# A change to a kernel

A Trainium2 kernel in Tile for eight cores. Each change is traced through the code before it is run; then its result is given, and at the end why.

## The inputs

From the reference program:

~~~python
D_MODEL = 2048
BATCH = 1
SEQ = 128
DEPTH = 1
DEC_BATCH = 1
DEC_SEQ = 512
PAST_LEN = 128
GRID_W = 64
D_MIX = D_MODEL
D_FOURIER = D_MIX // 4
N_FOURIER_GROUPS = 4
FOURIER_GROUP = D_FOURIER // N_FOURIER_GROUPS
D_DELTA = D_MIX - D_FOURIER
HEAD_DIM = 128
N_HEADS = D_DELTA // HEAD_DIM
N_DIR = 2
CONV_K = 3
CHUNK = 64
D_IN = 2 * D_FOURIER + 4 * D_DELTA + 2 * N_DIR * N_HEADS
EPS = 1e-6
kernel_name = "hybrid_fourier_gdn_diffusion_step"
_drawn_inputs = setup_float32
def setup_float32(seed: int = 0) -> dict:
    key = jax.random.key(0)
    ks = jax.random.split(key, 16)
    f32 = jnp.float32
    x_prompt = jax.random.normal(ks[0], (BATCH, SEQ, D_MODEL), f32)
    x_sample = jax.random.normal(ks[1], (DEC_BATCH, DEC_SEQ, D_MODEL), f32)
    state_ctx = 0.1 * jax.random.normal(
        ks[2], (DEC_BATCH, DEPTH, N_DIR, N_HEADS, HEAD_DIM, HEAD_DIM), f32)
    c = jax.random.normal(ks[3], (DEC_BATCH, D_MODEL), f32)
    c_ctx = jax.random.normal(ks[4], (D_MODEL,), f32)
    norm_w = 1.0 + 0.02 * jax.random.normal(ks[5], (DEPTH, D_MODEL), f32)
    w_mod = 0.5 * D_MODEL ** -0.5 * jax.random.normal(ks[6], (DEPTH, D_MODEL, 3 * D_MODEL), f32)
    b_mod = 0.02 * jax.random.normal(ks[7], (DEPTH, 3 * D_MODEL), f32)
    w_in = D_MODEL ** -0.5 * jax.random.normal(ks[8], (DEPTH, D_MODEL, D_IN), f32)
    conv_w = CONV_K ** -0.5 * jax.random.normal(ks[9], (DEPTH, CONV_K, 3 * D_DELTA), f32)
    a_log = jnp.log(jax.random.uniform(ks[10], (DEPTH, N_DIR, N_HEADS), f32, 1.0, 16.0))
    dt_bias = 0.5 * jax.random.normal(ks[11], (DEPTH, N_DIR, N_HEADS), f32)
    gnorm_w = 1.0 + 0.02 * jax.random.normal(ks[12], (DEPTH, HEAD_DIM), f32)
    w_out = D_MIX ** -0.5 * jax.random.normal(ks[13], (DEPTH, D_MIX, D_MODEL), f32)
    final_norm_w = 1.0 + 0.02 * jax.random.normal(ks[14], (D_MODEL,), f32)
    return {"x_prompt": x_prompt, "x_sample": x_sample, "state_ctx": state_ctx,
            "c": c, "c_ctx": c_ctx, "norm_w": norm_w, "w_mod": w_mod, "b_mod": b_mod,
            "w_in": w_in, "conv_w": conv_w, "a_log": a_log, "dt_bias": dt_bias,
            "gnorm_w": gnorm_w, "w_out": w_out, "final_norm_w": final_norm_w}
def setup_float32(seed=0):
    import zlib
    import numpy as np
    out = dict(_drawn_inputs(seed))
    spreads = {}
    factors = {'state_ctx': 8.0, 'gnorm_w': 8.0, 'final_norm_w': 2.785}
    for name, (base, spread) in spreads.items():
        noise = np.random.default_rng([zlib.crc32(name.encode()), seed]).standard_normal(out[name].shape)
        drawn = base * np.exp(spread * noise) if base else spread * noise
        out[name] = __import__('jax').numpy.asarray(drawn.astype(out[name].dtype))
    for name, factor in factors.items():
        out[name] = (out[name] * factor).astype(out[name].dtype)
    return out
def setup_inputs():
    return {k: jnp.asarray(v).astype(jnp.bfloat16) for k, v in setup_float32(0).items()}
~~~

## The kernel

This version passes the check below. Parts that the changes do not touch are left out, as marked.

~~~python
import numpy as np
import ml_dtypes
import concourse.bass as bass
from concourse import mybir
BF = mybir.dt.bfloat16
F32 = mybir.dt.float32
AL = mybir.AluOpType
ACTF = mybir.ActivationFunctionType
bf16 = ml_dtypes.bfloat16
D = 2048
KT = 16
TOK = 640
# ... lines 13 to 17 left out
def _tables():
# ... lines 19 to 23 left out
    blk32 = (i[:, None] // 32 == i[None, :] // 32) * 1.0
# ... lines 25 to 28 left out
    cols = [ident, ones, 128.0 * ones, tri[0], tri[1], -stri[0], -stri[1], blk32]
# ... lines 30 to 35 left out
    cols += [np.tile(compact(ident), (1, 10))]
# ... lines 37 to 49 left out
def kernel(tc, ins, outs):
    nc = tc.nc
    V, S, G, P, SY = nc.vector, nc.scalar, nc.gpsimd, nc.tensor, nc.sync
# ... lines 53 to 61 left out
    conv_w = ins["conv_w"][0]
    main_cm = tc.tile_pool(name="main", bufs=1)
    main = main_cm.__enter__()
    ps_cm = tc.tile_pool(name="ps", bufs=2, space=bass.MemoryType.PSUM)
    ps = ps_cm.__enter__()
    early_cm = tc.tile_pool(name="early", bufs=1)
    early = early_cm.__enter__()
    def work(shape, dt=F32):
        return ps.tile(shape, dt, name="w", tag="w", bufs=2)
    def twork(shape, dt=F32):
        return ps.tile(shape, dt, name="t", tag="t", bufs=3)
    def pwork(shape, dt=F32):
        return ps.tile(shape, dt, name="pp", tag="pp", bufs=2)
    def cyc(shape, dt=F32):
        ctr[0] += 1
        return (work, twork, pwork, twork, work, pwork, twork)[ctr[0] % 7](shape, dt)
    cin = early.tile([32, 128], BF, name="cin")
    SY.dma_start(out=cin[0:16, :], in_=ins["c_ctx"].rearrange("(k p) -> k p", p=128))
    SY.dma_start(out=cin[16:32, :], in_=ins["c"][0].rearrange("(k p) -> k p", p=128))
    sm = main.tile([128, small_np.shape[1]], BF, name="sm")
    SY.dma_start(out=sm[:, 0:384], in_=small_d[:, 0:384])
    nin = early.tile([16, 128], BF, name="nin")
    S.dma_start(out=nin[:], in_=ins["norm_w"][0].rearrange("(k p) -> k p", p=128))
    gwr = early.tile([1, 128], BF, name="gwr")
    S.dma_start(out=gwr[:], in_=ins["gnorm_w"][:, :])
    al = main.tile([128, 2, 2, 12], BF, name="al")
    S.dma_start(out=al[:, 0], in_=ins["a_log"][0:1].broadcast_to((128, 2, 12)))
    S.dma_start(out=al[:, 1], in_=ins["dt_bias"][0:1].broadcast_to((128, 2, 12)))
    pid = SY.partition_id()
    pidv = V.partition_id()
    j = pid % 4
    f = pid // 4
    jv = pidv % 4
    fv = pidv // 4
    wm = early.tile([128, KT, 2, 256], BF, name="wm")
# ... lines 97 to 102 stand in the diff
    SY.dma_start(out=bm[:], in_=ins["b_mod"].rearrange("o (t c) -> o t c", t=3)[:, :, bass.ds(pid * 256, 256)])
    for q in range(2):
        for t in range(2):
            SY.dma_start(out=wm[:, 8 * q:8 * q + 8, t, :], in_=wmv[:, 8 * q:8 * q + 8, t, bass.ds(pid * 256, 256)])
    winv = w_in.rearrange("(k p) c -> p k c", p=128)
    wab = main.tile([128, KT, 48], BF, name="wab")
    hA = j + f * 8
    colA = hA * 128
    colB = (j + 4) * 128
    wcol = {
        "qA": colA + 1024, "kA": colA + 2560, "vA": colA + 4096, "zA": colA + 5632,
        "kB": colB + 2560, "vB": colB + 4096,
        "qB": j * 128 + (1 - f) * 1536,
        "zB": j * 128 + 512 + (1 - f) * 5632,
    }
    wt = {}
    def load_w(n, after=None):
        wt[n] = main.tile([128, KT, 128], BF, name="w_" + n, tag="wt", bufs=5)
# ... lines 121 to 128 stand in the diff
    fwb = main.tile([128, 256], BF, name="fwb")
# ... lines 130 to 140 stand in the diff
        load_w("vB")
        SY.dma_start(out=s0[:, 0], in_=sctx[:, :, bass.ds(hA, 1), :].rearrange("d r h e -> d r (h e)"))
        SY.dma_start(out=s0[:, 1], in_=sctx[:, :, bass.ds(j + 4, 1), :].rearrange("d r h e -> d r (h e)"))
        SY.dma_start(out=fwb[:], in_=ins["final_norm_w"].rearrange("(o c) -> o c", o=1)[:, bass.ds(pid * 256, 256)].broadcast_to((128, 256)))
    def smc(i):
        return sm[:, 128 * i:128 * i + 128]
    ident, ones, ones128 = smc(0), smc(1), smc(2)
    tri = [smc(3), smc(4)]
    tri2 = sm[:, 384:640].rearrange("p (d c) -> p d c", d=2)
    stri2 = sm[:, 640:896].rearrange("p (d c) -> p d c", d=2)
    blk32 = smc(7).rearrange("p (o b c) -> p o b c", o=1, b=4)
    lmask = [sm[:, 1024 + 256 * k:1280 + 256 * k].rearrange("p (d c) -> p d c", d=2) for k in range(6)]
    cmask = sm[:, 2560:2624].rearrange("p (o x) -> p o x", o=1)
    idc = sm[:, 2624:2944]
    mb2 = sm[:, 2944:3200].rearrange("p (o x) -> p o x", o=1)
    epst = main.tile([128, 2], F32, name="epst")
    V.memset(epst[:, 0:1], EPS)
    V.memset(epst[:, 1:2], 128 * EPS)
# ... lines 159 to 169 stand in the diff
    V.tensor_tensor(sc[:], th0[:], cin[:], AL.mult)
    sT = main.tile([128, 2, KT], BF, name="sT")
    nwT = early.tile([128, KT], F32, name="nwT")
    gw = main.tile([128, 1], F32, name="gw")
    p1 = work([128, 32], BF)
    P.transpose(p1[:], sc[:], ident[0:32, 0:32])
    V.tensor_copy(sT[:], p1[:].rearrange("p (s k) -> p s k", s=2))
    p2 = work([128, 32], BF)
    P.transpose(p2[:, 0:16], nin[:], ident[0:16, 0:16])
    V.tensor_copy(nwT[:], p2[:, 0:16])
    p3 = work([128, 32], BF)
# ... lines 181 to 184 left out
    hT = main.tile([128, KT, TOK], BF, name="hT", tag="h20")
    dg = [early.tile([128, 128], BF, name="dg%d" % tt) for tt in range(5)]
    def xprep(tt):
        xj = early.tile([128, D], BF, name="xj", tag="xj", bufs=2)
        if tt in (1, 3):
            V.scalar_tensor_tensor(xj[:], x[:, tt, :], 1.0, x[:, tt, :], AL.mult, AL.mult, accum_out=xss[:, tt:tt + 1])
        else:
            S.activation(xj[:], x[:, tt, :], ACTF.Square, accum_out=xss[:, tt:tt + 1])
        rsqrt(xr[:, tt:tt + 1], xss[:, tt:tt + 1], 1.0 / D)
        V.tensor_scalar(dg[tt][:], ident, xr[:, tt:tt + 1], None, AL.mult)
    for tt in range(5):
        xprep(tt)
    pm = work([128, 4, 2])
# ... lines 198 to 206 left out
    with tc.collective(replica_groups=GR, shared_outs=[moda[:]], sems=1) as cc:
        (recv,) = cc.sems
        inc = cc.remote_dma_broadcast_einops(moda[:], modm[:], remote_sem=recv, repeat="R p f -> S p R f")
        cc.wait_inc(recv, inc, acquire=[moda[:]])
# ... lines 211 to 218 left out
    for k4 in range(0, KT, 4):
        pp4 = work([128, 4, 128])
        for k in range(k4, k4 + 4):
            pt = twork([128, 512])
# ... lines 223 to 235 left out
    mid_cm = tc.tile_pool(name="mid", bufs=1, reuse_waits="tile")
    mid = mid_cm.__enter__()
    scr_cm = tc.tile_pool(name="scr", bufs=2, reuse_waits="tile")
    scr = scr_cm.__enter__()
# ... lines 240 to 242 left out
    zs = mid.tile([128, 2, TOK], BF, name="zs")
    uT = mid.tile([128, TOK], BF, name="uT")
    Xt = [None, None]
    pps = {}
    def proj(n):
        pp = pwork([128, 512])
        pq = ps.tile([128, 128], F32, name="pq", tag="pq", bufs=1)
        for k in range(KT):
            P.matmul(pp[:], lhsT=wt[n][:, k, :], rhs=hT[:, k, 0:512], start=(k == 0), stop=(k == KT - 1))
            P.matmul(pq[:], lhsT=wt[n][:, k, :], rhs=hT[:, k, 512:640], start=(k == 0), stop=(k == KT - 1))
        pps[n] = pp, pq
    def post(n):
        s = 0 if n[1] == "A" else 1
        pp, pq = pps[n]
        if n[0] == "z":
            zx = scr.tile([128, 642], BF, name="zx", tag="y")
            V.tensor_copy(zx[:, 512:640], pq[:])
            S.copy(zx[:, 0:512], pp[:])
            th = scr.tile([128, 642], F32, name="th", tag="th", bufs=3)[:, 0:TOK]
            sigmoid(th[:], zx[:, 0:TOK])
            V.tensor_tensor(zs[:, s, :], zx[:, 0:TOK], th[:], AL.mult)
            return
        xp = scr.tile([128, 644], BF, name="xp")
        G.memset(xp[:, 0:1], 0.0)
        G.memset(xp[:, 513:515], 0.0)
        G.memset(xp[:, 643:644], 0.0)
        S.copy(xp[:, 515:643], pq[:])
        S.copy(xp[:, 1:513], pp[:])
        if n == "qB":
            G.tensor_copy(uT[:, 0:512], xp[:, 1:513])
            G.tensor_copy(uT[:, 512:640], xp[:, 515:643])
        ci = cidx[n]
        cv = scr.tile([128, 642], F32, name="cv", tag="cv", bufs=2)
# ... lines 276 to 294 stand in the diff
            S.activation(rl[:, 512:640], p2[:], ACTF.Ln, bias=epst[:, ep:ep + 1])
            rs = scr.tile([128, TOK], BF, name="rs", tag="rsb")
            S.activation(rs[:], rl[:], ACTF.Exp, scale=-0.5)
            dst = kq[s][:, 0 if n[0] == "k" else 1, :]
# ... lines 299 to 305 stand in the diff
        else:
            pt = work([128, 5, 128], BF)
            for t in range(5):
                off = 128 * t if t < 4 else 514
                P.transpose(pt[:, t, :], y[:, off:off + 128], ident)
            S.copy(vtm[s][:], pt[:])
    def expand(eng, out, in_, mask):
        n = in_.shape[1]
        eng.tensor_tensor(out, in_.rearrange("p n (o c) -> p n o c", o=1).broadcast_to((128, n, 4, 32)),
                          mask.broadcast_to((128, n, 4, 32)), AL.mult)
    UG = ((0, 4), (4, 4), (8, 2))
    work2 = twork
    def solve_units(s):
        for t0, nt in GROUPS:
            pk = twork([128, 2, 128])
            for t in range(nt):
                kc = kq[s][:, 0, 128 * (t0 + t):128 * (t0 + t) + 128]
                P.matmul(pk[:, t, :], lhsT=kc, rhs=kc, start=True, stop=True)
            uv = un[s][t0 // 2][:].rearrange("p (t d) c -> p t d c", d=2)
            V.tensor_tensor(uv, pk[:, 0:nt].rearrange("p t (o c) -> p t o c", o=1).broadcast_to((128, nt, 2, 128)), uv, AL.mult)
        ub = scr.tile([128, 10, 128], BF, name="ub", tag="ub", bufs=2)
        for i, (u0, nu) in enumerate(UG):
            V.tensor_tensor(ub[:, u0:u0 + nu], un[s][i][:], smc(7).rearrange("p (o c) -> p o c", o=1).broadcast_to((128, nu, 128)), AL.mult)
        return ub
    def solve(s):
        ub = solve_units(s)
        yield
        pG = twork([128, 320])
        P.matmul(pG[:], lhsT=ident, rhs=idc, start=True, stop=False)
        for u in range(10):
            P.matmul(pG[:, 32 * u:32 * u + 32], lhsT=ub[:, u, :], rhs=idc[:, 0:32], start=False, stop=(u == 9))
        Yc = scr.tile([128, 10, 32], BF, name="Yc", tag="Yc", bufs=3)
        V.tensor_tensor(Yc[:].rearrange("p (t d) c -> p t (d c)", d=2), pG[:].rearrange("p (t x) -> p t x", t=5),
                        cmask.broadcast_to((128, 5, 64)), AL.mult)
        Xc = scr.tile([128, 10, 32], BF, name="Xc", tag="Xc", bufs=3)
        V.transpose(Xc[:].rearrange("p n c -> p (n c)"), Yc[:].rearrange("p n c -> p (n c)"))
        for li in range(len(CLEVELS)):
            yield
            pG = twork([128, 10, 32])
            P.matmul(pG[:].rearrange("p n c -> p (n c)"), lhsT=ident, rhs=idc, start=True, stop=False)
            for u in range(10):
                P.matmul(pG[:, u, :], lhsT=ub[:, u, :], rhs=Yc[:, u, :], start=False, stop=(u == 9))
            Gb = scr.tile([128, 10, 4, 32], BF, name="Gb", tag="Gb", bufs=2)
            Gv = Gb[:].rearrange("p (t d) b c -> p d t b c", d=2)
            Gc = scr.tile([128, 10, 32], BF, name="Gc", tag="Gc", bufs=2)
            S.copy(Gc[:], pG[:])
            pv = Gc[:].rearrange("p (t d) c -> p d t c", d=2)
            for d in range(2):
                expand(V, Gv[:, d], pv[:, d], lmask[li][:, d:d + 1, :].rearrange("p o (b c) -> p o b c", b=4))
            pX = twork([128, 10, 32])
            for u in range(10):
                P.matmul(pX[:, u, :], lhsT=Gb[:, u].rearrange("p b c -> p (b c)"), rhs=Xc[:, u, :], start=True, stop=True)
            Xc = scr.tile([128, 10, 32], BF, name="Xc", tag="Xc", bufs=3)
            S.copy(Xc[:], pX[:])
# ... lines 360 to 416 stand in the diff
            pk = work([128, 2, 128])
# ... lines 418 to 424 stand in the diff
    vn = [mid.tile([128, 5, 2, 128], BF, name="vn%d" % s) for s in range(2)]
    St = [[[None] * 5 for _ in range(2)] for _ in range(2)]
    def cstep(s, d, t, prompt, want_state):
        idx = 5 * s + t
        pv = cyc([128, 128])
        P.matmul(pv[:], lhsT=Xt[s][:, t, d, :], rhs=vtm[s][:, t, :], start=True, stop=prompt)
        if not prompt:
            P.matmul(pv[:], lhsT=wT[s][t // 2][:, 2 * (t % 2) + d, :], rhs=St[s][d][t], start=False, stop=True)
        S.copy(vn[s][:, t, d, :], pv[:])
        if want_state:
            pS = cyc([128, 128])
            P.matmul(pS[:], lhsT=kd[s][:, 2 * t + d, :], rhs=vn[s][:, t, d, :], start=True, stop=True)
            if prompt:
                V.tensor_copy(sfin[:, s, d, :], pS[:])
            else:
                Sn = mid.tile([128, 128], BF, name="S_%d_%d_%d" % (s, d, t))
# ... lines 441 to 447 stand in the diff
        ts_ = OG[g]
        n = len(ts_)
        po = work([128, 2, n, 128])
        for s in range(2):
# ... lines 452 to 458 stand in the diff
                    P.matmul(po[:, s, i, :], lhsT=a, rhs=b, start=(q == 0), stop=(q == len(seq) - 1))
        pof = po[:].rearrange("p s i c -> p (s i c)")
        W = 256 * n
        sq = scr.tile([128, 642], BF, name="sq", tag="sq")
        S.activation(sq[:, 0:W], pof, ACTF.Square)
        p1 = twork([128, 512])
        P.matmul(p1[:, 0:W], lhsT=ones, rhs=sq[:, 0:W], start=True, stop=True)
        rs = scr.tile([128, TOK], F32, name="rs", tag="th", bufs=3)
        rsqrt(rs[:, 0:W], p1[:, 0:W], 1.0 / 128)
        tm = scr.tile([128, 642], BF, name="tm", tag="y")
        V.scalar_tensor_tensor(tm[:, 0:W], rs[:, 0:W], gw[:, 0:1], pof, AL.mult, AL.mult)
        yg = mid.tile([128, 2, n, 128], BF, name="yT%d" % g)
        t0 = ts_[0]
        st = (ts_[1] - ts_[0]) if n == 2 else 1
# ... lines 473 to 479 stand in the diff
    proj("kA")
    pab = work([128, 5, 48])
    for tt in range(5):
        for k in range(KT):
            P.matmul(pab[:, tt, :], lhsT=hT[:, k, 128 * tt:128 * tt + 128], rhs=wab[:, k, :], start=(k == 0), stop=(k == KT - 1))
    proj("kB")
# ... lines 486 to 492 stand in the diff
    alsel = main.tile([128, 2, 2, 2], F32, name="alsel")
    hs = [jv + fv * 8, jv + 4]
    for s in range(2):
        V.tensor_copy(ab[:, s], abt[:, :, :, bass.ds(hs[s], 1)].rearrange("p t x o -> p t (x o)"))
        V.tensor_copy(alsel[:, s], al[:, :, :, bass.ds(hs[s], 1)].rearrange("p t x o -> p t (x o)"))
    ea = main.tile([128, 2, 2], F32, name="ea")
    S.activation(ea[:], alsel[:, :, 0, :], ACTF.Exp)
    NU = 20
    ah = main.tile([128, 2, 5, 2], F32, name="ah")
    V.tensor_tensor(ah[:], ab[:, :, :, 0:2], alsel[:, :, 1, :].rearrange("p s (o d) -> p s o d", o=1).broadcast_to((128, 2, 5, 2)), AL.add)
    aab = main.tile([128, 2, 5, 2], F32, name="aab")
    V.scalar_tensor_tensor(aab[:], ah[:], -1.0, ah[:], AL.mult, AL.min)
    S.activation(aab[:], aab[:], ACTF.Exp)
    S.activation(aab[:], aab[:], ACTF.Ln, bias=1.0)
    V.scalar_tensor_tensor(aab[:], ah[:], 0.0, aab[:], AL.max, AL.add)
    la = main.tile([128, 2, 5, 2], F32, name="la")
    V.tensor_scalar(ea[:], ea[:], -1.0, None, AL.mult)
    V.tensor_tensor(la[:], aab[:], ea[:].rearrange("p s (o d) -> p s o d", o=1).broadcast_to((128, 2, 5, 2)), AL.mult)
# ... lines 511 to 516 left out
    S.activation(lnb[:], lnb[:], ACTF.Exp, scale=-1.0)
    S.activation(lnb[:], lnb[:], ACTF.Ln, bias=1.0)
    pgc = work([128, 2, 2, 10])
    for d in range(2):
        for g, lt in enumerate((tri[d], ones)):
            for i, lx in enumerate((lah, lal)):
                P.matmul(pgc[:, g, d, :], lhsT=lt, rhs=lx[:].rearrange("p s t d -> p (s t) d")[:, :, d], start=(i == 0), stop=(i == 1))
    ngc = main.tile([128, 2, 10], F32, name="ngc")
    V.tensor_scalar(ngc[:], pgc[:, 0], -1.0, None, AL.mult)
    neg = main.tile([128, 2, 10], F32, name="neg")
    S.activation(neg[:], pgc[:, 0], ACTF.Exp)
    V.tensor_scalar(neg[:], neg[:], -1.0, None, AL.mult)
    egl = main.tile([128, 2, 10], F32, name="egl")
    S.activation(egl[:], pgc[:, 1], ACTF.Exp)
# ... lines 531 to 533 left out
    V.tensor_tensor(kt_[:], ngb[:], pgc[:, 1], AL.add)
    S.activation(kt_[:], kt_[:], ACTF.Exp)
    decT = [main.tile([128, 5, 2, 128], BF, name="decT%d" % s, tag="dec%d" % s) for s in range(2)]
    eg = [main.tile([128, 4, 2, 128], BF, name="eg%d" % s, tag="eg%d" % s) for s in range(2)]
    un = [[main.tile([128, n, 128], BF, name="un%d_%d" % (s, i), tag="un%d_%d" % (s, i)) for i, n in enumerate((4, 4, 2))] for s in range(2)]
    GROUPS = ((0, 2), (2, 2), (4, 1))
    def decay(s):
        for t0, nt in GROUPS:
            pM = work([128, 2, 2, 128])
            P.matmul(pM[:, 0:nt].rearrange("p t d c -> p t (d c)"), lhsT=ident, rhs=mb2.broadcast_to((128, nt, 256)), start=True, stop=False)
            pG = work([128, 2, 2, 128]) if t0 < 4 else None
            for t in range(nt):
                for d in range(2):
                    for i, lx in enumerate((lah, lal)):
                        l = lx[:, s, t0 + t, d:d + 1].broadcast_to((128, 128))
                        P.matmul(pM[:, t, d, :], lhsT=l, rhs=tri[d], start=False, stop=(t == nt - 1 and d == 1 and i == 1))
                        if pG is not None:
                            P.matmul(pG[:, t, d, :], lhsT=l, rhs=tri[d], start=(i == 0), stop=(i == 1))
            for t in range(nt):
                for d in range(2):
                    u = 5 * s + t0 + t
                    S.activation(decT[s][:, t0 + t, d], pM[:, t, d], ACTF.Exp, bias=ngb[:, d, u:u + 1])
            V.tensor_tensor(un[s][t0 // 2][:].rearrange("p (t d) c -> p t d c", d=2), decT[s][:, t0:t0 + nt],
# ... lines 557 to 566 stand in the diff
    for r in range(8):
        rj, rf = r % 4, r // 4
        ra = 512 + 128 * (rj + 8 * rf)
        rb = 512 + 128 * (4 + rj) if rf == 0 else 128 * rj
        SY.dma_start(out=wo[:, 2 * r, :], in_=w_out[ra:ra + 128, bass.ds(pid * 256, 256)])
        SY.dma_start(out=wo[:, 2 * r + 1, :], in_=w_out[rb:rb + 128, bass.ds(pid * 256, 256)])
    load_w("qB")
    load_w("zA")
    load_w("zB")
    for i in range(2):
        wm2.append(main.tile([128, 8, 256], BF, name="wm2_%d" % i, tag="wt", bufs=5))
        SY.dma_start(out=wm2[i][:], in_=wmv[:, 8 * i:8 * i + 8, 2, bass.ds(pid * 256, 256)])
    gate = main.tile([128, 2, 256], F32, name="gate")
    uc = mid.tile([128, 5, 256], BF, name="uc")
    def gate_rows():
        pg = work([2, 256])
        for k in range(KT):
            P.matmul(pg[:], lhsT=sT[:, :, k], rhs=wm2[k // 8][:, k % 8, :], start=(k == 0), stop=False)
        P.matmul(pg[:], lhsT=ones[0:1, 0:2], rhs=bm[0:1, 2, :], start=False, stop=True)
        gr = scr.tile([2, 256], F32, name="gr", tag="rt", bufs=4)
        V.tensor_copy(gr[:], pg[:])
        sel = scr.tile([2, 2, 128], F32, name="sel", tag="rsb")
        for s in range(2):
            V.tensor_copy(sel[:, s, :], ident[0:2, s:s + 1].broadcast_to((2, 128)))
        pgb = work([128, 2, 256])
        for s in range(2):
            P.matmul(pgb[:, s, :], lhsT=sel[:, s, :], rhs=gr[:], start=True, stop=True)
        S.copy(gate[:], pgb[:])
    def four1():
        for t in range(5):
            pu = work([128, 256])
            P.matmul(pu[:], lhsT=uT[:, 128 * t:128 * t + 128], rhs=fftt[:, 0:256], start=True, stop=True)
            S.copy(uc[:, t, :], pu[:])
    def four2():
        pf = pwork([128, 512])
        pf2 = work([128, 128])
        for t in range(4):
            P.matmul(pf[:], lhsT=uc[:, t, 0:128], rhs=fftt[:, 512 + 512 * t:1024 + 512 * t], start=(t == 0), stop=False)
            P.matmul(pf[:], lhsT=uc[:, t, 128:256], rhs=fftt[:, 2560 + 512 * t:3072 + 512 * t], start=False, stop=(t == 3))
        P.matmul(pf2[:], lhsT=uc[:, 4, 0:128], rhs=fftt[:, 256:384], start=True, stop=False)
        P.matmul(pf2[:], lhsT=uc[:, 4, 128:256], rhs=fftt[:, 384:512], start=False, stop=True)
        S.copy(yfz[:, 0:512], pf[:])
        S.copy(yfz[:, 512:640], pf2[:])
    def slot_b():
        fm = mid.tile([128, 2], F32, name="fm")
        fmt = mid.tile([128, 2], F32, name="fmt")
        V.memset(fmt[:, 0:1], 0.0)
        V.memset(fmt[:, 1:2], 1.0)
# ... lines 615 to 622 stand in the diff
    oall = main.tile([128, 5 * D], BF, name="oall", tag="x20")
    xo = main.tile([128, 5, 256], BF, name="xo", tag="wt", bufs=5)
    V.tensor_copy(xo[:], x[:, :, bass.ds(pidv * 256, 256)])
    OFF = {0: 0, 1: 128, 2: 384}
    ssp = {}
    rr = {}
    so = outs[2][0, 0].rearrange("r h d e -> d r h e")
    for s in range(2):
        St[s][0][0] = s0[:, s, 0, :]
        St[s][1][3] = s0[:, s, 1, :]
    def chain(s):
        cstep(s, 0, 4, True, True)
        cstep(s, 1, 4, True, True)
        yield
        for i in range(4):
            cstep(s, 0, i, False, i < 3)
            cstep(s, 1, 3 - i, False, i < 3)
            yield
    so = outs[2][0, 0].rearrange("r h d e -> d r h e")
    yvs = {}
    def send(g):
        ts_ = OG[g]
        n = len(ts_)
        ya = yall[:, 16 * OFF[g]:16 * (OFF[g] + 128 * n)].rearrange("p (r f) -> p r f", r=8)
        with tc.collective(replica_groups=GR, shared_outs=[ya], sems=1) as cc:
            (recv,) = cc.sems
            inc = cc.remote_dma_broadcast_einops(ya, yT[g][:].rearrange("p s i c -> p (s i c)"), remote_sem=recv, repeat="R p f -> S p R f")
            cc.wait_inc(recv, inc, acquire=[ya])
        for i, tt in enumerate(ts_):
            yvs[tt] = ya.rearrange("p r (s i c) -> p r s i c", s=2, i=n)[:, :, :, i, :]
    def send_states():
        sall = [main.tile([128, 8, 256], BF, name="sall%d" % s, tag="wt", bufs=5) for s in range(2)]
        with tc.collective(replica_groups=GR, shared_outs=[t_[:] for t_ in sall], sems=1) as cc:
            (recv,) = cc.sems
            inc = 0
            for s, t_ in enumerate(sall):
                inc += cc.remote_dma_broadcast_einops(t_[:], sfin[:, s].rearrange("p b c -> p (b c)"), remote_sem=recv, repeat="R p f -> S p R f")
            cc.wait_inc(recv, inc, acquire=[t_[:] for t_ in sall])
        for s, t_ in enumerate(sall):
            sv = t_[:].rearrange("p r (d e) -> p d r e", d=2)
# ... lines 663 to 672 stand in the diff
        r_ = scr.tile([128, 642], F32, name="r_", tag="cv")[:, 0:256]
# ... lines 674 to 734 stand in the diff
    ps_cm.__exit__(None, None, None)
    main_cm.__exit__(None, None, None)
~~~

## The check

Each version is built for the chip and then run in the instruction-level simulator with its race detector on. The run must end, and the outputs must be finite and agree with the reference within bounds. A version can fail by a data race, a semaphore race, a deadlock, NaN or inf, wrong values, a read of memory that it has not written, or a refusal by the build. The simulator fills memory that was never written with NaN and refuses most reads of bytes that still belong to an earlier tile. Tile gives a tile its slot at its first write; tiles of one tag take their slots in the order in which the code first writes them, while other ready work may be reordered; a deadlock over slots is found when the kernel is built.

## Change 1, to the kernel above

~~~diff
--- before.py
+++ after.py
@@ -97,6 +97,8 @@
     wmv = w_mod.rearrange("(k p) (t c) -> p k t c", p=128, t=3)
     x = main.tile([128, 5, D], BF, name="x", tag="x20")
     xsrc = lambda tt: ins["x_prompt"][0] if tt == 4 else ins["x_sample"][0, 128 * tt:128 * tt + 128, :]
+    cw = main.tile([128, 6, 3], F32, name="cw")
+    cwb = main.tile([18, 128], BF, name="cwb")
     for tt in (0, 1, 2, 3, 4):
         SY.dma_start(out=x[:, tt, :], in_=xsrc(tt))
     bm = main.tile([1, 3, 256], BF, name="bm")
@@ -121,8 +123,6 @@
         if after is not None:
             V.tensor_copy(wt[n][:, 0, 0:1], after)
         SY.dma_start(out=wt[n][:], in_=winv[:, :, bass.ds(wcol[n], 128)])
-    cw = main.tile([128, 6, 3], F32, name="cw")
-    cwb = main.tile([18, 128], BF, name="cwb")
     cidx = {"qA": 0, "kA": 1, "vA": 2, "qB": 3, "kB": 4, "vB": 5}
     s0 = main.tile([128, 2, 2, 128], BF, name="s0")
     sctx = ins["state_ctx"][0, 0].rearrange("r h d e -> d r h e")
@@ -130,11 +130,11 @@
     wm2 = []
     def late_loads(modm):
         load_w("kA", modm[:, 0:1])
+        cv3 = conv_w.rearrange("t (i c) -> i t c", i=3)
+        for s_, c_ in ((0, colA), (1, colB)):
+            SY.dma_start(out=cwb[9 * s_:9 * s_ + 9, :], in_=cv3[:, :, bass.ds(c_, 128)])
         SY.dma_start(out=wab[:], in_=winv[:, :, 7168:7216])
         SY.dma_start(out=sm[:, 384:], in_=small_d[:, 384:])
-        for s, cc_ in ((0, colA), (1, colB)):
-            for i in range(3):
-                SY.dma_start(out=cwb[9 * s + 3 * i:9 * s + 3 * i + 3, :], in_=conv_w[:, bass.ds(cc_ + 1536 * i, 128)])
         load_w("kB")
         load_w("vA")
         load_w("qA")
@@ -159,11 +159,11 @@
     def rsqrt(out, in_, scale, e=0):
         S.activation(out, in_, ACTF.Ln, scale=scale, bias=epst[0:out.shape[0], e:e + 1])
         S.activation(out, out, ACTF.Exp, scale=-0.5)
-    def sigmoid(th, xin):
+    def sigmoid(th, xin, res=None):
         V.tensor_scalar(th, xin, -40.0, None, AL.max)
         S.activation(th, th, ACTF.Exp, scale=-1.0)
         S.activation(th, th, ACTF.Ln, bias=1.0)
-        S.activation(th, th, ACTF.Exp, scale=-1.0)
+        S.activation(th if res is None else res, th, ACTF.Exp, scale=-1.0)
     sc = early.tile([32, 128], BF, name="sc")
     th0 = early.tile([32, 128], F32, name="th0")
     sigmoid(th0[:], cin[:])
@@ -276,19 +276,22 @@
         c0 = scr.tile([128, 642], BF, name="c0", tag="sq")
         (V if n[0] == "k" else G).tensor_scalar(c0[:], xp[:, 0:642], cw[:, ci, 0:1], None, AL.mult)
         V.scalar_tensor_tensor(cv[:], xp[:, 1:643], cw[:, ci, 1:2], c0[:], AL.mult, AL.add)
-        V.scalar_tensor_tensor(cv[:], xp[:, 2:644], cw[:, ci, 2:3], cv[:], AL.mult, AL.add)
+        cvb = scr.tile([128, 642], BF, name="cvb", tag="cvb")
+        V.scalar_tensor_tensor(cvb[:], xp[:, 2:644], cw[:, ci, 2:3], cv[:], AL.mult, AL.add)
+        thb = scr.tile([128, 642], BF, name="thb", tag="cvb")
         th = scr.tile([128, 642], F32, name="th", tag="th", bufs=3)
-        sigmoid(th[:], cv[:])
+        sigmoid(th[:], cvb[:], thb[:])
         y = scr.tile([128, 642], BF, name="y", tag="y")
-        V.tensor_tensor(y[:], cv[:], th[:], AL.mult)
+        V.tensor_tensor(y[:], cvb[:], thb[:], AL.mult)
         if n[0] in "kq":
             sq = scr.tile([128, 642], BF, name="sq", tag="sq")
             (V if n[0] == "k" else G).tensor_tensor(sq[:], y[:], y[:], AL.mult)
             on = ones if n[0] == "k" else ones128
             ep = 0 if n[0] == "k" else 1
-            p1 = work([128, 512])
+            ring = twork if n[0] == "k" else work
+            p1 = ring([128, 512])
             P.matmul(p1[:], lhsT=on, rhs=sq[:, 0:512], start=True, stop=True)
-            p2 = work([128, 128])
+            p2 = ring([128, 128])
             P.matmul(p2[:], lhsT=on, rhs=sq[:, 514:642], start=True, stop=True)
             rl = scr.tile([128, TOK], F32, name="rl", tag="th", bufs=3)
             S.activation(rl[:, 0:512], p1[:], ACTF.Ln, bias=epst[:, ep:ep + 1])
@@ -299,7 +302,7 @@
             V.tensor_tensor(dst[:, 0:512], y[:, 0:512], rs[:, 0:512], AL.mult)
             V.tensor_tensor(dst[:, 512:640], y[:, 514:642], rs[:, 512:640], AL.mult)
             if n[0] == "k":
-                pt = work([128, 5, 128], BF)
+                pt = twork([128, 5, 128], BF)
                 for t in range(5):
                     P.transpose(pt[:, t, :], kq[s][:, 0, 128 * t:128 * t + 128], ident)
                 S.copy(ktm[s][:], pt[:])
@@ -360,57 +363,65 @@
             Yc = scr.tile([128, 10, 32], BF, name="Yc", tag="Yc", bufs=3)
             V.transpose(Yc[:].rearrange("p n c -> p (n c)"), Xc[:].rearrange("p n c -> p (n c)"))
         Xf = mid.tile([128, 5, 2, 128], BF, name="X%d" % s)
-        XY = []
+        X, Y = {}, {}
+        yield
         for u0, nu in UG:
+            Y[u0] = scr.tile([128, nu, 128], BF, name="Yn", tag="Yn%d_%d" % (s, u0), bufs=1)
+            expand(V, Y[u0][:, 0:nu].rearrange("p n (b c) -> p n b c", b=4), Yc[:, u0:u0 + nu], blk32)
+            X[u0] = scr.tile([128, nu, 128], BF, name="Xn", tag="Xn%d_%d" % (s, u0), bufs=1)
+            expand(V, X[u0][:, 0:nu].rearrange("p n (b c) -> p n b c", b=4), Xc[:, u0:u0 + nu], blk32)
+        for lvl in range(2):
             yield
-            Y = scr.tile([128, 4, 128], BF, name="Yn", tag="Yn", bufs=4)
-            expand(V, Y[:, 0:nu].rearrange("p n (b c) -> p n b c", b=4), Yc[:, u0:u0 + nu], blk32)
-            X = scr.tile([128, 4, 128], BF, name="Xn", tag="Xn", bufs=4)
-            expand(V, X[:, 0:nu].rearrange("p n (b c) -> p n b c", b=4), Xc[:, u0:u0 + nu], blk32)
-            for lvl in range(2):
-                yield
+            Gt = {}
+            Ga = scr.tile([128, 10, 128], BF, name="Gt", tag="ub", bufs=2)
+            for u0, nu in UG:
                 pG = twork([128, 4, 128])
                 for u in range(nu):
-                    P.matmul(pG[:, u, :], lhsT=un[s][u0 // 4][:, u, :], rhs=Y[:, u, :], start=True, stop=False)
+                    P.matmul(pG[:, u, :], lhsT=un[s][u0 // 4][:, u, :], rhs=Y[u0][:, u, :], start=True, stop=False)
                     P.matmul(pG[:, u, :], lhsT=ident, rhs=ident, start=False, stop=True)
-                Gt = scr.tile([128, 4, 128], BF, name="Gt", tag="Gt", bufs=4)
-                V.tensor_tensor(Gt[:, 0:nu].rearrange("p (t d) c -> p t (d c)", d=2), pG[:, 0:nu].rearrange("p (t d) c -> p t (d c)", d=2),
+                Gt[u0] = Ga[:, u0:u0 + nu]
+                V.tensor_tensor(Gt[u0].rearrange("p (t d) c -> p t (d c)", d=2), pG[:, 0:nu].rearrange("p (t d) c -> p t (d c)", d=2),
                                 lmask[4 + lvl].rearrange("p (o d) c -> p o (d c)", o=1).broadcast_to((128, nu // 2, 256)), AL.mult)
+            yield
+            for u0, nu in UG:
                 pX = twork([128, 4, 128])
                 for u in range(nu):
-                    P.matmul(pX[:, u, :], lhsT=Gt[:, u, :], rhs=X[:, u, :], start=True, stop=True)
+                    P.matmul(pX[:, u, :], lhsT=Gt[u0][:, u, :], rhs=X[u0][:, u, :], start=True, stop=True)
                 if lvl == 0:
-                    pY = pwork([128, 4, 128])
+                    pY = twork([128, 4, 128])
                     for u in range(nu):
-                        P.matmul(pY[:, u, :], lhsT=X[:, u, :], rhs=Gt[:, u, :], start=True, stop=True)
-                    Y = scr.tile([128, 4, 128], BF, name="Yn", tag="Yn", bufs=4)
-                    S.copy(Y[:, 0:nu], pY[:, 0:nu])
-                    X = scr.tile([128, 4, 128], BF, name="Xn", tag="Xn", bufs=4)
-                    S.copy(X[:, 0:nu], pX[:, 0:nu])
+                        P.matmul(pY[:, u, :], lhsT=X[u0][:, u, :], rhs=Gt[u0][:, u, :], start=True, stop=True)
+                    Y[u0] = scr.tile([128, nu, 128], BF, name="Yn", tag="Yn%d_%d" % (s, u0), bufs=1)
+                    S.copy(Y[u0][:, 0:nu], pY[:, 0:nu])
+                    X[u0] = scr.tile([128, nu, 128], BF, name="Xn", tag="Xn%d_%d" % (s, u0), bufs=1)
+                    if u0 == 4:
+                        V.tensor_copy(X[u0][:, 0:nu], pX[:, 0:nu])
+                    else:
+                        S.copy(X[u0][:, 0:nu], pX[:, 0:nu])
                 else:
                     S.copy(Xf[:].rearrange("p t d c -> p (t d) c")[:, u0:u0 + nu], pX[:, 0:nu])
+        Xt[s] = Xf
+    def wpart(s):
+        Xf = Xt[s]
         for u0 in (0, 4):
-            yield
             pW = twork([128, 4, 128])
             for u in range(4):
                 P.matmul(pW[:, u, :], lhsT=kge[s][:, u0 + u, :], rhs=Xf[:].rearrange("p t d c -> p (t d) c")[:, u0 + u, :], start=True, stop=True)
             wT[s][u0 // 4] = main.tile([128, 4, 128], BF, name="wT%d_%d" % (s, u0), tag="un%d_%d" % (s, u0 // 4))
             S.copy(wT[s][u0 // 4][:], pW[:])
-        Xt[s] = Xf
     kd = [None, None]
     kge = [None, None]
     wT = [[None, None], [None, None]]
     def kgscale(s):
-        kge[s] = main.tile([128, 8, 128], BF, name="kge%d" % s, tag="eg%d" % s)
+        kge[s] = mid.tile([128, 8, 128], BF, name="kge%d" % s)
         G.tensor_tensor(kge[s][:].rearrange("p (t d) c -> p t d c", d=2),
                         ktm[s][:, 0:4].rearrange("p t (o c) -> p t o c", o=1).broadcast_to((128, 4, 2, 128)),
                         neg[:, :, 5 * s:5 * s + 4].rearrange("p d (t o) -> p t d o", o=1).broadcast_to((128, 4, 2, 128)), AL.mult)
     def kscale(s):
-        kd[s] = main.tile([128, 10, 128], BF, name="kd%d" % s, tag="dec%d" % s)
+        kd[s] = mid.tile([128, 10, 128], BF, name="kd%d" % s)
         G.tensor_tensor(kd[s][:].rearrange("p (t d) c -> p t d c", d=2),
                         ktm[s][:].rearrange("p t (o c) -> p t o c", o=1).broadcast_to((128, 5, 2, 128)),
                         kt_[:, :, 5 * s:5 * s + 5].rearrange("p d (t o) -> p t d o", o=1).broadcast_to((128, 5, 2, 128)), AL.mult)
-    atT = [mid.tile([128, 5, 2, 128], BF, name="atT%d" % s) for s in range(2)]
     qg = [mid.tile([128, 4, 2, 128], BF, name="qg%d" % s) for s in range(2)]
     def attn(s):
         for t0, nt in GROUPS:
@@ -418,7 +429,7 @@
             for t in range(nt):
                 c0 = 128 * (t0 + t)
                 P.matmul(pk[:, t, :], lhsT=kq[s][:, 0, c0:c0 + 128], rhs=kq[s][:, 1, c0:c0 + 128], start=True, stop=True)
-            V.tensor_tensor(atT[s][:, t0:t0 + nt], pk[:, 0:nt].rearrange("p t (o c) -> p t o c", o=1).broadcast_to((128, nt, 2, 128)), decT[s][:, t0:t0 + nt], AL.mult)
+            V.tensor_tensor(decT[s][:, t0:t0 + nt], pk[:, 0:nt].rearrange("p t (o c) -> p t o c", o=1).broadcast_to((128, nt, 2, 128)), decT[s][:, t0:t0 + nt], AL.mult)
             if t0 < 4:
                 G.tensor_tensor(qg[s][:, t0:t0 + nt], kq[s][:, 1, 128 * t0:128 * (t0 + nt)].rearrange("p (t o c) -> p t o c", o=1, c=128).broadcast_to((128, nt, 2, 128)), eg[s][:, t0:t0 + nt], AL.mult)
     sfin = mid.tile([128, 2, 2, 128], BF, name="sfin")
@@ -441,7 +452,6 @@
                 V.scalar_tensor_tensor(Sn[:], St[s][d][t], egl[:, d, idx:idx + 1], pS[:], AL.mult, AL.add)
                 St[s][d][t + 1 if d == 0 else t - 1] = Sn[:]
     yfz = mid.tile([128, TOK], BF, name="yfz")
-    zm = mid.tile([128, 2, TOK], BF, name="zm")
     OG = {0: (4,), 1: (1, 2), 2: (0, 3)}
     yT = {}
     def ograd(g):
@@ -452,7 +462,7 @@
             for i, t in enumerate(ts_):
                 seq = []
                 for d in range(2):
-                    seq.append((vn[s][:, t, d, :], atT[s][:, t, d, :]))
+                    seq.append((vn[s][:, t, d, :], decT[s][:, t, d, :]))
                     if t < 4:
                         seq.append((St[s][d][t], qg[s][:, t, d, :]))
                 for q, (a, b) in enumerate(seq):
@@ -473,7 +483,7 @@
         def cols(ap):
             v = ap[:, :, 0:512].rearrange("p s (t c) -> p s t c", c=128) if t0 < 4 else ap[:, :, 512:640].rearrange("p s (t c) -> p s t c", c=128)
             return v[:, :, t0:t0 + st * (n - 1) + 1:st, :] if t0 < 4 else v
-        V.tensor_tensor(yg[:], tm[:, 0:W].rearrange("p (s i c) -> p s i c", s=2, i=n), cols(zm[:]), AL.mult)
+        V.tensor_tensor(yg[:], tm[:, 0:W].rearrange("p (s i c) -> p s i c", s=2, i=n), cols(zs[:]), AL.mult)
         yfv = yfz[:].rearrange("p (o t) -> p o t", o=1)
         V.tensor_tensor(yg[:, 1], yg[:, 1], cols(yfv)[:, 0], AL.add)
         yT[g] = yg
@@ -486,7 +496,6 @@
     p4 = work([128, 32], BF)
     P.transpose(p4[:, 0:18], cwb[:], ident[0:18, 0:18])
     V.tensor_copy(cw[:], p4[:, 0:18].rearrange("p (s t) -> p s t", s=6))
-    post("kA")
     abt = main.tile([128, 5, 4, 12], F32, name="abt")
     V.tensor_copy(abt[:], pab[:].rearrange("p t (x h) -> p t x h", h=12))
     ab = main.tile([128, 2, 5, 4], F32, name="ab")
@@ -557,10 +566,14 @@
                             stri2.rearrange("p (o d) c -> p o d c", o=1).broadcast_to((128, nt, 2, 128)), AL.mult)
             if t0 < 4:
                 S.activation(eg[s][:, t0:t0 + nt], pG[:, 0:nt], ACTF.Exp)
+    post("kA")
+    post("kB")
     decay(0)
+    decay(1)
+    for s in range(2):
+        kgscale(s)
+        kscale(s)
     proj("vA")
-    post("kB")
-    decay(1)
     fftt = mid.tile([128, big_np.shape[1]], BF, name="fftt")
     SY.dma_start(out=fftt[:], in_=big_d[:, :])
     wo = mid.tile([128, KT, 256], BF, name="wo")
@@ -615,8 +628,7 @@
         V.tensor_copy(fm[:, 0:1], fmt[:, bass.ds(fv, 1)])
         V.tensor_copy(fm[:, 1:2], fmt[:, bass.ds(1 - fv, 1)])
         V.scalar_tensor_tensor(yfz[:], yfz[:], fm[:, 0:1], zs[:, 1, :], AL.mult, AL.mult)
-        S.copy(zm[:, 0, :], zs[:, 0, :])
-        V.tensor_scalar(zm[:, 1, :], zs[:, 1, :], fm[:, 1:2], None, AL.mult)
+        V.tensor_scalar(zs[:, 1, :], zs[:, 1, :], fm[:, 1:2], None, AL.mult)
     late_cm = tc.tile_pool(name="late", bufs=1, reuse_waits="tile")
     late = late_cm.__enter__()
     yall = main.tile([128, 2 * TOK * 8], BF, name="yall", tag="h20")
@@ -663,10 +675,16 @@
             for d in range(2):
                 for h0, r0 in (((0, 0), (8, 4)) if s == 0 else ((4, 0),)):
                     SY.dma_start(out=so[:, d, h0:h0 + 4, :], in_=sv[:, d, r0:r0 + 4, :])
-    def outp(tt):
-        ssp = late.tile([128, 2], F32, name="ssp%d" % tt)
-        V.memset(ssp[:, 1:2], 0.0)
-        rf = scr.tile([128, 642], BF, name="rf", tag="y")[:, 0:256]
+    RG = ((4,), (1, 2), (0, 3))
+    ROFF = (0, 1, 3)
+    rfs, ssps = {}, {}
+    def rsetup():
+        for g, ts_ in enumerate(RG):
+            rfs[g] = main.tile([128, len(ts_), 256], BF, name="rf%d" % g, tag="wt", bufs=5)
+            ssps[g] = late.tile([128, 4], F32, name="ssp%d" % g)
+            V.memset(ssps[g][:], 0.0)
+    def outp(g, i):
+        tt = RG[g][i]
         po = cyc([128, 256])
         for k in range(KT):
             P.matmul(po[:], lhsT=yvs[tt][:, k // 2, k % 2, :], rhs=wo[:, k, :], start=(k == 0), stop=(k == KT - 1))
@@ -674,61 +692,73 @@
         V.tensor_tensor(r_, po[:], gate[:, 0 if tt == 4 else 1, :], AL.mult)
         V.tensor_tensor(r_, r_, xo[:, tt, :], AL.add)
         jk = scr.tile([128, 642], BF, name="jk", tag="sq")
-        S.activation(jk[:, 0:256], r_, ACTF.Square, accum_out=ssp[:, 0:1])
-        V.tensor_tensor(rf, r_, fwb[:], AL.mult)
-        return rf, ssp
-    def rsend(tt, rf, ssp):
-        ssa = late.tile([128, 8, 2], F32, name="ssa%d" % tt)
-        oa = oall[:, D * tt:D * tt + D].rearrange("p (r f) -> p r f", r=8)
+        S.activation(jk[:, 0:256], r_, ACTF.Square, accum_out=ssps[g][:, i:i + 1])
+        V.tensor_tensor(rfs[g][:, i, :], r_, fwb[:], AL.mult)
+    def rsend(g):
+        n = len(RG[g])
+        ssa = late.tile([128, 8, 4], F32, name="ssa%d" % g)
+        oa = oall[:, D * ROFF[g]:D * (ROFF[g] + n)].rearrange("p (r f) -> p r f", r=8)
         with tc.collective(replica_groups=GR, shared_outs=[oa, ssa[:]], sems=1) as cc:
             (recv,) = cc.sems
-            inc = cc.remote_dma_broadcast_einops(oa, rf, remote_sem=recv, repeat="R p f -> S p R f")
-            inc += cc.remote_dma_broadcast_einops(ssa[:], ssp[:], remote_sem=recv, repeat="R p f -> S p R f")
+            inc = cc.remote_dma_broadcast_einops(oa, rfs[g][:].rearrange("p i c -> p (i c)"), remote_sem=recv, repeat="R p f -> S p R f")
+            inc += cc.remote_dma_broadcast_einops(ssa[:], ssps[g][:], remote_sem=recv, repeat="R p f -> S p R f")
             cc.wait_inc(recv, inc, acquire=[oa, ssa[:]])
-        return ssa
-    def fin(tt, ssa):
-        rst = late.tile([128, 1], F32, name="rst%d" % tt)
-        V.tensor_reduce(rst[:], ssa[:].rearrange("p r t -> p t r")[:, 0:1, :], mybir.AxisListType.X, AL.add)
+        rst = late.tile([128, 4], F32, name="rst%d" % g)
+        V.tensor_reduce(rst[:], ssa[:].rearrange("p r t -> p t r"), mybir.AxisListType.X, AL.add)
         rsqrt(rst[:], rst[:], 1.0 / D)
-        oa = oall[:, D * tt:D * tt + D]
-        V.tensor_scalar(oa, oa, rst[:], None, AL.mult)
-        dst = outs[0][0] if tt == 4 else outs[1][0, 128 * tt:128 * tt + 128, :]
-        SY.dma_start(out=dst, in_=oa)
-    todo = [lambda: proj("qA"), lambda: post("vA"), lambda: proj("vB"), lambda: post("qA"),
-            lambda: proj("qB"), lambda: attn(0), lambda: (kgscale(0), kscale(0)), lambda: post("vB"),
-            lambda: proj("zA"), lambda: post("qB"), lambda: proj("zB"), lambda: attn(1),
-            lambda: (kgscale(1), kscale(1)), four1, four2, lambda: post("zA"), lambda: post("zB"), slot_b]
+        for i, tt in enumerate(RG[g]):
+            ov = oa.rearrange("p r (i c) -> p r i c", i=n)[:, :, i, :]
+            V.tensor_scalar(ov, ov, rst[:, i:i + 1], None, AL.mult)
+            dst = outs[0][0] if tt == 4 else outs[1][0, 128 * tt:128 * tt + 128, :]
+            SY.dma_start(out=dst.rearrange("p (r c) -> p r c", r=8), in_=ov)
     gens = [solve(0), solve(1)]
     while gens:
         for q in list(gens):
             if next(q, "end") == "end":
                 gens.remove(q)
-        for w_ in todo[:2]:
-            w_()
-        todo = todo[2:]
-    for w_ in todo:
-        w_()
+    proj("qA")
+    post("vA")
+    proj("vB")
+    post("qA")
+    proj("qB")
+    attn(0)
+    post("vB")
+    proj("zA")
+    post("qB")
+    attn(1)
+    proj("zB")
+    post("zA")
+    post("zB")
+    gate_rows()
+    four1()
+    four2()
+    slot_b()
+    wpart(0)
+    wpart(1)
     chains = [chain(0), chain(1)]
-    pend = {}
     for i in range(5):
         for c in chains:
             next(c)
-        if i == 1:
-            send_states()
+        if i == 0:
             ograd(0)
             send(0)
+            rsetup()
+        elif i == 1:
+            send_states()
+        elif i == 2:
+            outp(0, 0)
         elif i == 3:
+            rsend(0)
             ograd(1)
             send(1)
     ograd(2)
     send(2)
-    gate_rows()
-    pend[4] = outp(4)
-    pend[4] = rsend(4, *pend[4])
-    for tt, prev in ((1, 4), (2, 1), (0, 2), (3, 0)):
-        pend[tt] = rsend(tt, *outp(tt))
-        fin(prev, pend[prev])
-    fin(3, pend[3])
+    for i in range(2):
+        outp(1, i)
+    rsend(1)
+    for i in range(2):
+        outp(2, i)
+    rsend(2)
     late_cm.__exit__(None, None, None)
     scr_cm.__exit__(None, None, None)
     mid_cm.__exit__(None, None, None)
~~~

### Trace

1. The hunks in order.
 - `cw`, `cwb` allocated earlier in `main`, same shapes.
 - `late_loads`: six `cwb` DMAs become two, using `cv3`, and move ahead of `wab`.
 - `sigmoid` gains `res`.
 - `post`: new scr tag `cvb` (bf16, default 2 slots); k uses PSUM ring `t` instead of `w`.
 - `solve`: `Yn`/`Xn` get per-unit tags with one slot, `Gt` becomes slices of a tile of tag `ub`, `pY` moves to `t`; `wpart` is split off.
 - `kge`, `kd` move to `mid`; `atT` goes and `decT` is scaled in place.
 - `zm` goes and `zs` is masked in place.
 - `post("kA")`/`post("kB")` move after the gate math; `decay`, `kgscale`, `kscale` follow.
 - Tail: `outp`/`rsend` work by groups of 1, 2, 2 row tiles; `rf` is in tag `wt`; the schedule is straight-line.

2. `cwb`. `cv3 = conv_w.rearrange("t (i c) -> i t c", i=3)` is [3,3,1536]; the slice is [3,3,128], 1152 elements, into `cwb[9*s_:9*s_+9, :]`, also 1152. Row order is 9s+3i+t, the order `p4[:, 0:18].rearrange("p (s t) -> p s t", s=6)` expects. The largest column start is 11·128=1408, and 1408+128=1536 is in bounds. The SBUF side steps partitions in dim 0 only, as the Trainium skill's DMA page demands. The two sides differ in rank; that page describes copies whose sides are split differently, so the chip likely takes it. Whether the builder compares ranks is not shown, which leaves a small risk.

3. `post`. Columns 0:642 of `cvb` come from `xp` 2:644, and all of `xp` is written (0, 1:513, 513:515, 515:643, 643). `sigmoid(th[:], cvb[:], thb[:])` writes `th` three times, then `thb`. Slots of tag `cvb`: `cvb(kA)` 0, `thb(kA)` 1, `cvb(kB)` waits for y of kA, which needs only slots 0 and 1. First-write order matches code order, so no cycle. For k, `p1`, `p2`, `pt` take three `t` slots, and each is read by ScalarE into SBUF.

4. Does moving `post("kA")` close a cycle? `pq` has one slot, so `proj("kB")`'s first write of it waits for `S.copy(xp[:, 515:643], pq[:])` of kA, now after `neg`, which needs the `pgc` matmuls, which stand after `proj("kB")` on TensorE. In strict code order that would be a circle. No data edge joins them: the kA copy needs only kA's matmuls and `xp`; `pgc` needs `pab`, `lah`, `lal` and `w` slots. The unready kB write can be passed by ready work, and the kA copy is ready as soon as kA ends. No cycle. Later projections follow the same form: `proj("qA")` waits for the vA copy in the next line, which waits for nothing of qA.

5. `solve`, s=0, lvl 0. `Ga` needs a `ub` slot; `ub(0)`'s last readers are the last CLEVELS matmuls, already behind it. Order in code: ub0, ub1, Ga00, Ga10, then `pX`/`pY` of both, Ga01, Ga11. Ga01 waits for readers of Ga00 that come earlier. Units (0,4), (4,4), (8,2) write slices 0:4, 4:8, 8:10, all ten. Replacing `Y[u0]` (one slot) waits for `pG` of lvl 0; replacing `X[u0]` waits for `pX` and `pY`, both issued with the old handle. At lvl 1 the handles are the new tiles. `pG` is [128,4,128] fp32, exactly one 2 KiB bank; each start/stop pair finishes before the next `start=True`, so clearing the bank's bits harms no open sum.

6. `wpart` runs after `Xt[s] = Xf` and before any chain. `wT` takes tag `un%d_%d`, whose last readers are the lvl-1 `pG` matmuls. `kge` and `kd` are written from `ktm`, `neg`, `kt_` after both `post("k.")`, so their inputs exist. With their old tags `eg` and `dec` their first writes would wait for readers of `eg` and `decT` that stand later in the code, `attn` among them; they have been moved out accordingly.

7. `decT` in place: output and second input are the same elements; the other reader, `un` in `decay`, precedes. `ograd` reads `decT` after `attn`. `zs`: `yfz` reads `zs[:, 1, :]` in the line before `V.tensor_scalar(zs[:, 1, :], ...)`, and nothing after it wants the unmasked half.

8. Tag `wt`, five slots, first writes: kA, kB, vA, qA, vB, qB, zA, zB, wm2_0, wm2_1, xo, sall0, sall1, rf0, rf1, rf2. `rsetup` names rf at i=0, but rf0 is first written at i=2, after sall at i=1. `gate_rows` now precedes the chains, so wm2 slots serve rf0 and rf1. rf2 finds xo still live, yet sall0, sall1 or rf0 will be released by their transfers. No cycle.

9. Tail. At i=0 the prompt tile t=4 is complete, so `ograd(0)` has its `vn`. At i=3 the forward chain has done 0,1,2 and the backward one 3,2,1, enough for `ograd(1)` on (1,2). `outp(0,0)` at i=2 uses `gate`, `xo` and `yvs[4]`, all written. ROFF 0,1,3 with sizes 1,2,2 tile `oall`'s five blocks. `oa` is [128,8,256n], `rfs` gives 256n; the view `p r (i c)` picks tile i, and `dst` is [128,8,256] likewise. `ssps` is zeroed, so columns beyond n reduce to 0 and `rsqrt` stays finite through EPS.

10. Space. mid: +4096+5120−5120−2560 = +1536. scr: `cvb` 2×1312=+2624; `Yn`, `Xn`, `Gt` go from 12288 to 5120+5120 = −2048. late: about −64. Net +2048 bytes. The printed tiles give main about 91648, mid 65600, scr 55712 (counting `rt` as four 1024-byte slots although one tile uses it), late 576: about 213536, against 208 KiB = 212992.

11. Step 10 is not decisive. If `rt`'s unused slots are not charged, the sum drops by 3072 to 210464 and fits; how they are charged, and some tiles in left-out lines, are not visible. The Trainium skill's SBUF page gives the limit only as approximate. So space is a real risk without a proven overflow.

12. Precision: `cvb` and `thb` are bf16 where `cv` and `th` were fp32; `y` was bf16 anyway, so the added error is of the same size as one already there. No accumulation changes dtype.

13. Weighing. No ordering or indexing fault stands. The riskiest new access is the reuse of tag `ub` by `Ga`, closed by `P.matmul(pG[:, u, :], lhsT=ub[:, u, :], ...)` ending before it. What remains is a build refusal, for space or for the `cwb` ranks; neither is certain. The forecast is a pass.

Verdict before the run: it passes the check (chance of passing: 66 in 100).

### Result

The version was refused by the build.

~~~text
ValueError: Not enough space for pool "scr" with 54.40625 kb per partition, max_allocated=0 in MemoryType.SB. There was 54.34375 kb per partition left
Pool allocated at kernel.py:239
~~~

## Trying a fix

Step 10 found it: its scr total, 55712 bytes, is the message's 54.40625 kb, so all four `rt` slots are charged. Only 54.34375 kb, 55648 bytes, is left. The repair must supply these 64 bytes and 576 for `late`; `gr` fits a 1280-byte `rsb` slot.

~~~diff
--- before.py
+++ after.py
@@ -597,5 +597,5 @@
             P.matmul(pg[:], lhsT=sT[:, :, k], rhs=wm2[k // 8][:, k % 8, :], start=(k == 0), stop=False)
         P.matmul(pg[:], lhsT=ones[0:1, 0:2], rhs=bm[0:1, 2, :], start=False, stop=True)
-        gr = scr.tile([2, 256], F32, name="gr", tag="rt", bufs=4)
+        gr = scr.tile([2, 256], F32, name="gr", tag="rsb")
         V.tensor_copy(gr[:], pg[:])
         sel = scr.tile([2, 2, 128], F32, name="sel", tag="rsb")
~~~

Dropping `rt` frees 4096 bytes: scr becomes 51616, leaving 4032 for the 576 of `late`. `gr` and `sel` live together, but `rsb` has two slots, last used by `rs` of qA and qB, whose readers wait for neither tile, so no cycle arises. The space message counts tiles from later lines, so the `cwb` copies were likely already accepted. A slot deadlock or race in the new schedule, hidden until now, remains the main risk. Chance of passing: 77 in 100.

The patched version passed the check.

The run confirms that the patched version builds and passes; it was not run on a chip. The patch cures the shortage for the check and keeps every part of the change. `gr` gives up its own tag: its first write now waits for a `rsb` slot that an earlier `rs` held. The printed lines show no further tag with unused slots to mend. The rank of the `cwb` copies, only "likely" in the forecast, is settled by the build.

## Why change 1 failed

The rule that decides is Tile's slot charge: a tag costs `bufs` slots of its largest tile, padded to 32 bytes, whether or not its tiles use them. The message supplies the limit. Before the change 2048 bytes were spare once `scr` was allocated and before `late`. The change adds 576 to `scr` and 1536 to `mid`, 2112 in all, and so overdraws that spare.

On a chip. The build refuses this version, so no program exists and nothing reaches a chip.

The trace in hindsight. Step 11 went wrong. It set step 10's overflow aside with "If `rt`'s unused slots are not charged, the sum drops by 3072". `tag="rt", bufs=4` declares four slots, and step 10's figure for `scr`, which counts them all, was exact to the byte.

Its total of 213536 stood 544 over the 212992 it used as the limit, while the same count for the earlier kernel gives 211488, which fits. Step 10 was therefore evidence for a refusal, and step 13 let a supposed discount outweigh it. The total remained an estimate: without `late` it is 212960, just under that limit, whereas `scr` was already refused, so main and mid or the limit were off by 96 in all.

Step 13 called the `ub` reuse the riskiest access and rightly closed it; it also kept space as a remaining risk, yet forecast a pass.

To carry over. When a change adds a tag to a nearly full SBUF pool or moves tiles between pools, charge every tag its declared `bufs` times its padded largest tile, used or not, and compare the net growth with the earlier kernel's spare bytes. Let an overflow found that way stand unless a printed rule lifts it.
